# A change to a kernel

A Trainium2 kernel in raw Bass for eight cores. Each change is traced through the code before it is run; then its result is given, and at the end why.

## The inputs

From the reference program:

~~~python
D_MODEL = 1024
BATCH = 4
SEQ = 8192
DEPTH = 1
HEAD_DIM = 64
ATTN_HEADS = 8
KV_HEADS = 2
Q_PER_KV = ATTN_HEADS // KV_HEADS
WINDOW = 128
BLOCK = 128
ATTN_WIDTH = ATTN_HEADS * HEAD_DIM
KV_WIDTH = KV_HEADS * HEAD_DIM
POOL_WINDOWS = (2, 4, 8, 16)
POOL_GROUPS = len(POOL_WINDOWS)
POOL_WIDTH = D_MODEL - ATTN_WIDTH
POOL_GROUP_DIM = POOL_WIDTH // POOL_GROUPS
MIX_WIDTH = ATTN_WIDTH + POOL_WIDTH
IN_WIDTH = ATTN_WIDTH + 2 * KV_WIDTH + POOL_WIDTH
D_FF = ((8 * D_MODEL // 3 + 127) // 128) * 128
N_MOD = 9
ALPHA = (2.0 * DEPTH) ** 0.25
BETA = (8.0 * DEPTH) ** -0.25
LN_EPS = 1e-5
NEG_INF = -1e30
kernel_name = "hybrid_swa_sink_pool_macaron_deepnorm_adaln"
def setup_inputs(seed: int = 0) -> dict:
    key = jax.random.key(seed)
    ks = jax.random.split(key, 24)
    L, D, F = DEPTH, D_MODEL, D_FF
    nrm = lambda k, shape, s: jax.random.normal(k, shape, jnp.float32) * s
    col_scale = jnp.concatenate([
        jnp.ones((ATTN_WIDTH + KV_WIDTH,), jnp.float32),
        jnp.full((KV_WIDTH + POOL_WIDTH,), BETA, jnp.float32)])
    return {
        "x": nrm(ks[0], (BATCH, SEQ, D), 1.0),
        "c": nrm(ks[1], (BATCH, D), 1.0),
        "w_ada": nrm(ks[2], (L, D, N_MOD * D), 0.5 * D ** -0.5),
        "b_ada": nrm(ks[3], (L, N_MOD * D), 0.02),
        "ffn1_w_gate": nrm(ks[4], (L, D, F), D ** -0.5),
        "ffn1_w_up": nrm(ks[5], (L, D, F), BETA * D ** -0.5),
        "ffn1_w_down": nrm(ks[6], (L, F, D), BETA * F ** -0.5),
        "ln1_g": 1.0 + nrm(ks[7], (L, D), 0.02),
        "ln1_b": nrm(ks[8], (L, D), 0.02),
        "w_in": nrm(ks[9], (L, D, IN_WIDTH), D ** -0.5) * col_scale,
        "attn_sinks": nrm(ks[10], (L, ATTN_HEADS), 0.5),
        "pool_w_mix": nrm(ks[11], (L, POOL_GROUPS, POOL_GROUP_DIM, POOL_GROUP_DIM), POOL_GROUP_DIM ** -0.5),
        "pool_scale": 1.0 + nrm(ks[12], (L, POOL_WIDTH), 0.1),
        "w_out": nrm(ks[13], (L, MIX_WIDTH, D), BETA * MIX_WIDTH ** -0.5),
        "ln2_g": 1.0 + nrm(ks[14], (L, D), 0.02),
        "ln2_b": nrm(ks[15], (L, D), 0.02),
        "ffn2_w_gate": nrm(ks[16], (L, D, F), D ** -0.5),
        "ffn2_w_up": nrm(ks[17], (L, D, F), BETA * D ** -0.5),
        "ffn2_w_down": nrm(ks[18], (L, F, D), BETA * F ** -0.5),
        "ln3_g": 1.0 + nrm(ks[19], (L, D), 0.02),
        "ln3_b": nrm(ks[20], (L, D), 0.02),
    }
~~~

## The kernel

This version passes the check below. Parts that the changes do not touch are left out, as marked.

~~~python
import numpy as np
import ml_dtypes
from contextlib import ExitStack
import concourse.bass as bass
import concourse.mybir as mybir
from concourse.bass_utils import run_bass_kernel_spmd
F32 = mybir.dt.float32
BF16 = mybir.dt.bfloat16
ALU = mybir.AluOpType
AF = mybir.ActivationFunctionType
D = 1024
FF = 2816
NFC = 22
SEQ = 8192
NOWN = 32
NBLK = 33
TOK_OWN = 4096
ALPHA = 2.0 ** 0.25
LN_EPS = 1e-5
EPS_POST = LN_EPS / (ALPHA * ALPHA)
POOL_WINDOWS = (2, 4, 8, 16)
PG = 2048
NPAGE = 33
GSC = (0.5 / ALPHA, 1.0 / ALPHA, 0.5 / ALPHA)
TILES0 = [[4 * t + i for i in range(4)] for t in range(6)] + [[24 + 3 * t + i for i in range(3)] for t in range(3)]
TILES1 = [[4 * t + i for i in range(4)] for t in range(8)]
MIX_TILES = [[4 * t + 1 + j for j in range(4)] for t in range(8)]
MODS = range(2, 8)
DOT_FC = (3, 4, 7, 8, 11, 12, 15, 16)
class Tally:
    def __init__(self, nc, es, known):
        self.nc, self.es, self.known = nc, es, known
        self.sem, self.value, self.now = {}, {}, {}
    def named(self, name):
        if name not in self.sem:
            self.sem[name] = self.es.enter_context(self.nc.semaphore("s_" + name))
            self.value[name] = 0
        return self.sem[name]
    def up(self, name, key=None, by=1):
        s = self.named(name)
        self.value[name] += by
        assert (name, key) not in self.now, (name, key)
        self.now[name, key] = self.value[name]
        return s, by
    def at(self, name, key=None):
        s = self.named(name)
        return s, (self.known[name, key] if self.known else 1)
class Banks:
    def __init__(self):
        self.stamp, self.clock, self.taken = [0] * 8, 0, [[] for _ in range(8)]
    def pick(self, n):
        best = None
        for b in range(0, 8, n):
            key = max(self.stamp[b:b + n]) + (4 if n == 1 and self.stamp[b] >= 0 and self.stamp[b ^ 1] >= 0 else 0)
            if min(self.stamp[b:b + n]) >= 0 and (best is None or key < best[0]):
                best = (key, b)
        for i in range(best[1], best[1] + n):
            self.stamp[i] = -1
        return best[1]
    def give(self, b, n, *events):
        self.clock += 1
        for i in range(b, b + n):
            self.stamp[i] = self.clock
            self.taken[i] = list(events)
def gu_page(f, fc):
    return fc if f == 0 else (11 + fc if fc < 8 else 14 + fc if fc < 19 else fc)
def dn_page(f, fc):
    return 22 + fc // 2 if f == 0 else fc // 2
def dn_off(f, fc):
    return (22 * PG if f == 0 else 0) + fc * D
def row_steps(f, t, fc):
    tiles = TILES0 if f == 0 else TILES1
    if t + 1 == len(tiles) or (f == 0 and t == 1):
        return []
    first, step = (10, 3) if (f, t) == (0, 0) else (8, 3) if (f, t) == (1, 0) else (5, 4)
    j, ph = divmod(fc - first, step)
    return [("r%d" % (ph + 1), tiles[t + 1][j])] if fc >= first and ph < 2 and j < len(tiles[t + 1]) else []
# ... lines 78 to 90 left out
def down_steps(f, t, b, h):
    blks = (TILES0 if f == 0 else TILES1)[t]
    if f == 1:
        return ([("p3", blks[b - 1])] if b else []) if h == 0 else [("p1", blks[b]), ("p2", blks[b])]
    if h == 0:
        return [("p3", blks[b - 1]), ("p4", blks[b - 1])] if b else []
    if t == len(TILES0) - 1 and b == len(blks) - 1:
        return [("p5", blks[b - 1]), ("p6", blks[b - 1])]
    return [("p5", blks[b - 1]), ("p1", blks[b]), ("p6", blks[b - 1]), ("p2", blks[b])] if b else [("p1", blks[b]), ("p2", blks[b])]
def seam_steps(n):
    return {0: [("p1", 32), ("p2", 32)], 1: [("p3", 32), ("p4", 32)], 2: [("p5", 32), ("p6", 32)]}.get(n, [])
def row_slot(j):
    return 4 - j % 2
def row_ends(blks):
    return [[b for j, b in enumerate(blks) if j % 2 == i][-1] for i in range(2)]
def stat_slot(f, blk, second):
    if (f, blk) == (0, 32):
        return 6 + second
    k = [b.index(blk) for b in (TILES0 if f == 0 else TILES1) if blk in b][0]
    return 2 * (k % 2) + second
def mix_slot(n):
    return (n + 3) % 5
def e_slot(n):
    return n % 2 + (2 if n < 2 else 0)
def raw_slot(T):
    return min(T, 1) + 2
PLAN = [([("k", 4)], [("q", 0), ("q", 1)]), ([("q", 2), ("q", 3)], []), ([("v", 0)], [("v", 1)]), ([("v", 2)], [("v", 3)])]
CASTS = {n: [("g", (n + 4) % 17)] for n in range(15)}
CASTS.update({20: [("g", 17)], 23: [("g", 2)], 25: [("g", 3)], 24: [("g", 18)], 26: [("g", 21)], 28: [("d", i) for i in range(5)], 30: [("g", 19)],
              31: [("g", 20), ("d", 9), ("d", 10)]})
def build_program():
    known, spot = {}, {}
    build_once(known, spot)
    return build_once(known, spot)
def build_once(known, spot):
    nc = bass.Bass("TRN2", target_bir_lowering=False)
    def din(name, shape, dt=F32):
        return nc.dram_tensor(name, list(shape), dt, kind="ExternalInput").ap()
# ... lines 129 to 133 left out
    wdn_d = [din(f"wdn{f}", [NFC, 128, D]) for f in range(2)]
    lng_d = [din(f"lng{i}", [1, D]) for i in range(3)]
    lnb_d = [din(f"lnb{i}", [1, D]) for i in range(3)]
    w_in_d = din("w_in", [128, 8 * 1280])
    w_out_d = din("w_out", [8, 128, D])
    wmixT_d = din("wmixT", [128, 4 * 128])
    small_d = din("small", [128, 9])
    ident_d = din("ident", [128, 128], BF16)
    masks_d = din("masks", [128, 3 * 128], BF16)
    amat_d = din("amat", [128, 12 * 128], BF16)
    out_c = nc.dram_tensor("out_c", [NOWN, 128, D], F32, kind="ExternalOutput").ap()
    scr_x1 = nc.dram_tensor("scr_x1", [NBLK, 128, D], F32).ap()
    scr_x2 = nc.dram_tensor("scr_x2", [NOWN, 128, D], F32).ap()
    scr_n = [nc.dram_tensor(f"scr_n{i}", [NBLK, 128, D], BF16).ap() for i in range(3)]
    scr_g = [nc.dram_tensor(f"scr_g{i}", [1, D], F32).ap() for i in range(3)]
    with ExitStack() as es:
        tally = Tally(nc, es, known)
        up, at = tally.up, tally.at
        bank = Banks()
        def sb(name, shape, dt=F32):
            return es.enter_context(nc.sbuf_tensor("t_" + name, list(shape), dt))
        W = sb("W", [128, NPAGE * PG], BF16)
# ... lines 156 to 173 left out
        mhalf = sb("mhalf", [128, 1])
        mv = sb("mv", [128, 8, 2])
        rs = sb("rs", [128, 8, 2])
        ps = es.enter_context(nc.psum_tensor("ps", [128, 8, 512], F32))
        aT = aTt[:].rearrange("p (f n) -> p f n", n=512)
        nrow = [nn[:, i * D:(i + 1) * D] for i in range(3)]
        nwide = nn[:, 0:2 * D].bitcast(F32)
        def turned(v):
            return v.rearrange("p (j k n) -> p k j n", j=4, n=32)
        def pair(b):
            return ps[:, b:b + 2, :].rearrange("p a n -> p (a n)")
        def page(p, n=1):
            return W[:, p * PG:(p + n) * PG]
        AO = 5120
        E_v = [v.rearrange("p (j k n) -> p j k n", j=2, k=2)
               for v in [aTt[:, AO + i * 2048:AO + 2048 + i * 2048] for i in range(2)] + [page(17), page(18)]]
        attn_v = [aTt[:, 9216 + i * 512:9728 + i * 512].rearrange("p (c n) -> p c n", n=128) for i in range(2)]
        pool_v = [aTt[:, 10240 + i * 512:10752 + i * 512].rearrange("p (c n) -> p c n", n=128) for i in range(2)]
        vp = W[:, 9 * PG:9 * PG + 6 * 640].rearrange("p (s n) -> p s n", n=640)
        kT = W[:, 19 * PG:19 * PG + 1024].rearrange("p (s n) -> p s n", n=128)
        amat = W[:, 20 * PG:20 * PG + 1536].rearrange("p (s n) -> p s n", n=128)
        masks = W[:, 20 * PG + 1536:20 * PG + 1920].rearrange("p (s n) -> p s n", n=128)
        qT = [page(21).rearrange("p (c n) -> p c n", n=512), nn[:, 0:2 * D].rearrange("p (c n) -> p c n", n=512)]
        win_v = page(0, 5).rearrange("p (k n) -> p k n", n=1280)
        wo_v = page(5, 4).rearrange("p (c n) -> p c n", n=D)
        den = sgt[:].rearrange("p a n -> p (a n)").bitcast(F32)
        x0_v = [aTt[:, 11264 - 2048 * (i + 1):11264 - 2048 * i].bitcast(F32) for i in range(4)]
        n0_v = [nrow[0], nrow[1], nrow[2], aTt[:, 0:D]]
        stage = [page(17 + j).bitcast(F32) for j in range(16)]
        x2_v = [page(p).bitcast(F32) for p in (31, 32)]
        H = [v.rearrange("p (g k n) -> p g k n", k=8, n=32) for v in (hT[:], nrow[2], page(11, 2), page(13, 2))]
        halo = W[:, 19 * PG + 1024:20 * PG].rearrange("p (k n) -> p k n", k=8)
        mixed_v = [v.rearrange("p (k n) -> p k n", k=8) for v in (page(15, 2), page(11, 2), hT[:], aTt[:, 0:4096])]
        def mod_v(T):
            return halo if T < 0 else mixed_v[T if T < 2 else 2 + T % 2]
        gspot = [(lng[:], "lng"), (lnb[:], "lnb"), (gate[:], "gate"), (nwide, "nwide")]
        last0 = len(TILES0) - 1
        def tensor(e):
            def take(n):
                b = bank.pick(n)
                for name, key in bank.taken[b] + (bank.taken[b + 1] if n == 2 and bank.taken[b + 1] != bank.taken[b] else []):
                    e.wait_ge(*at(name, key))
                return b
            def gateup(f, t, fc, T, rows_wait=None):
# ... lines 218 to 228 left out
                else:
                    for gu in range(2):
                        for kc in range(8):
                            o = p * PG + gu * 1024 + kc * 128
                            ins = e.matmul(ps[:, b + gu, 0:T], lhsT=W[:, o:o + 128], rhs=H[0][:, 0:T // 32, kc, :], start=(kc == 0), stop=(kc == 7))
                ins.then_inc(*up("gateup", (f, t, fc)))
                bank.give(b, 2, ("act", (f, t, fc)))
            def down(f, b, h, k, lo, hi):
                for fc in range(lo, hi):
                    o = dn_off(f, fc) + h * 512
                    ins = e.matmul(ps[:, k, :], lhsT=aT[:, fc, b * 128:(b + 1) * 128], rhs=W[:, o:o + 512], start=(fc == 0), stop=(fc == NFC - 1))
                return ins
            def proj_qk(T, c, nb=4):
                b = take(1)
                spot["qk", T, c] = b
                if c == 4 and T < 1:
                    e.wait_ge(*at("w_in"))
                if c == 4:
                    if T > 0:
                        e.wait_ge(*at("h_act", ("mix", T, 7 if T == 1 else 6)))
                        if T > 1:
                            e.wait_ge(*at("h_dve", ("mix", T, 7)))
                    else:
                        e.wait_ge(*(at("h_dve", ("mix", T, 7)) if T < 0 else at("h_act", ("mix", T, 7))))
                n = nb * 128
                for kc in range(8):
                    ins = e.matmul(ps[:, b, 0:n], lhsT=win_v[:, kc, c * 128:(c + 1) * 128], rhs=mod_v(T)[:, kc, :], start=(kc == 0), stop=(kc == 7))
                ins.then_inc(*up("proj", (T, c)))
                bank.give(b, 1, ("qk", (T, c)))
            def proj_v(T, j, blk):
                b = take(2)
                spot["v", blk] = b
                for kc in range(8):
                    for h in range(2):
                        ins = e.matmul(ps[:, b + h, 0:320], lhsT=mod_v(T)[:, kc, j * 128:(j + 1) * 128], rhs=win_v[:, kc, 640 + h * 320:960 + h * 320],
                                       start=(kc == 0), stop=(kc == 7))
                ins.then_inc(*up("values", blk))
                bank.give(b, 2, ("vcopy", blk))
            def scores(n):
# ... lines 268 to 272 left out
                for jj in range(2):
                    sl = (n - 1 + jj) % 8
                    b = take(2)
                    spot["sc", n, jj] = b
                    for kv in range(2):
                        ins = e.matmul(ps[:, b + kv, :].rearrange("p (c q) -> p c q", c=4), lhsT=kT[kv * 64:(kv + 1) * 64, sl, :],
                                       rhs=qT[qb][kv * 64:(kv + 1) * 64, :, (n % 4) * 128:(n % 4 + 1) * 128], start=True, stop=True)
                    ins.then_inc(*up("scores", (n, jj)))
                    bank.give(b, 2, ("exp", (n, jj)))
            def attend(n):
                gb, ie = n + 1, e_slot(n)
                sp_, sc_ = (gb - 1) % 6, gb % 6
                b = take(2)
                spot["at", n] = b
                e.wait_ge(*at("mask", (n, 1)))
                for jj in range(2):
                    for kv in range(2):
                        ins = e.matmul(ps[kv * 64:(kv + 1) * 64, b + 1, :], lhsT=ones[:], rhs=E_v[ie][:, jj, kv, :], start=(jj == 0), stop=(jj == 1))
                ins.then_inc(*up("denom", n))
                e.wait_ge(*at("vcopy", gb))
                for jj, sl in ((0, sp_), (1, sc_)):
                    for kv in range(2):
                        ins = e.matmul(ps[kv * 64:(kv + 1) * 64, b, :], lhsT=vp[:, sl, kv * 64:(kv + 1) * 64], rhs=E_v[ie][:, jj, kv, :],
                                       start=(jj == 0), stop=(jj == 1))
                ins.then_inc(*up("numer", n))
                b2 = take(1)
                spot["pool", n] = b2
                if n == 0:
                    e.wait_ge(*at("mix_ld", "masks"))
                a0 = 8 if n == 0 else 4
                for g in range(4):
                    e.matmul(ps[:, b2, g * 128:(g + 1) * 128], lhsT=vp[:, sp_, 128 + g * 128:256 + g * 128], rhs=amat[:, g, :], start=True, stop=False)
                    ins = e.matmul(ps[:, b2, g * 128:(g + 1) * 128], lhsT=vp[:, sc_, 128 + g * 128:256 + g * 128], rhs=amat[:, a0 + g, :],
                                   start=False, stop=True)
                ins.then_inc(*up("pools", n))
                bank.give(b2, 1, ("pcopy", n))
                bank.give(b, 2, ("attn", n))
            def mix_out(n):
                b = take(2)
                spot["out", n] = b
                e.wait_ge(*at("pcopy", n))
                e.wait_ge(*at("attn", n))
                if n == 0:
                    e.wait_ge(*at("fold", 7))
                for h in range(2):
                    for c in range(8):
                        l = attn_v[n % 2][:, c, :] if c < 4 else pool_v[n % 2][:, c - 4, :]
                        ins = e.matmul(ps[:, b + h, :], lhsT=l, rhs=wo_v[:, c, h * 512:(h + 1) * 512], start=(c == 0), stop=(c == 7))
                ins.then_inc(*up("mixed", n))
                bank.give(b, 2, ("resid", ("mix", n)))
            def fold(c):
                b = take(2)
                spot["fold", c] = b
                if c == 0:
                    e.wait_ge(*at("wmix", 3))
                e.wait_ge(*at(f"xld{c % 3}", ("fold", c)))
                for h in range(2):
                    ins = e.matmul(ps[:, b + h, :], lhsT=xs[3][:, c * 128:(c + 1) * 128], rhs=xs[c % 3][:, h * 512:(h + 1) * 512], start=True, stop=True)
                ins.then_inc(*up("folded", c))
                bank.give(b, 2, ("fold", c))
            def seam(b, h):
                if (b, h) == (0, 0):
                    proj_qk(-1, 4, 1)
                    proj_v(-1, 0, 0)
                    proj_qk(0, 4)
                elif (b, h) == (0, 1):
                    proj_qk(0, 0)
                    proj_qk(0, 1)
                elif (b, h) == (1, 0):
                    proj_qk(0, 2)
                    proj_qk(0, 3)
                    proj_v(0, 0, 1)
                elif (b, h) == (1, 1):
                    scores(0)
                    proj_v(0, 1, 2)
                elif (b, h) == (2, 0):
                    scores(1)
                    proj_v(0, 2, 3)
            e.wait_ge(*at("const", "small"))
            e.wait_ge(*at("rows0", 3))
            for q in range(2):
# ... lines 354 to 356 left out
                for j in range(4):
                    kc = 4 * q + j
                    for i in range(4):
                        ins = e.transpose(out=tv[:, j, i * 128:(i + 1) * 128], in_=n0_v[i][:, kc * 128:(kc + 1) * 128], identity=ident[:])
                ins.then_inc(*up("turned", q))
                bank.give(b, 2, ("h_act", ("ffn", 0, 0, 4 * q + 1)), ("h_dve", ("ffn", 0, 0, 4 * q + 3)))
            for f, tiles in ((0, TILES0), (1, TILES1)):
# ... lines 364 to 431 left out
        def scalar(e):
            def silu(f, t, fc):
                T = len((TILES0 if f == 0 else TILES1)[t]) * 128
                i, b = fc % 2, spot.get(("gu", f, t, fc), 0)
                e.wait_ge(*at("gateup", (f, t, fc)))
                if fc >= 2:
                    e.wait_ge(*at("act", (f, t, fc - 2)))
                elif t:
                    e.wait_ge(*at("act", (f, t - 1, NFC - 2 + fc)))
                e.activation(out=sgt[:, i, 0:T], in_=ps[:, b, 0:T], func=AF.Silu).then_inc(*up("silu", (f, t, fc)))
            def modulate(stage, mi, hb, nb, kcs):
                for kc in kcs:
                    v = H[hb][:, 0:4 * nb, kc, :]
                    e.wait_ge(*at(f"hT{hb}", stage + (3,)))
                    e.activation(out=v, in_=v, func=AF.Identity, scale=msc[:, 3 * mi + 1, kc:kc + 1],
                                 bias=msc[:, 3 * mi, kc:kc + 1]).then_inc(*up("h_act", stage + (kc,)))
            def mix_modulate(T, kcs):
                k = raw_slot(T)
                e.wait_ge(*at(f"hT{k}", ("mix", T, 3)))
                if T == 2:
                    e.wait_ge(*at("gateup", (0, last0, 21)))
                elif T == 3:
                    e.wait_ge(*at("down", (0, last0, 2, 1)))
                elif T > 3:
                    e.wait_ge(*at("values", 4 * T - 4))
                for kc in kcs:
                    e.activation(out=mod_v(T)[:, kc, :].rearrange("p (g n) -> p g n", n=32), in_=H[k][:, :, kc, :], func=AF.Identity,
                                 scale=msc[:, 4, kc:kc + 1], bias=msc[:, 3, kc:kc + 1]).then_inc(*up("h_act", ("mix", T, kc)))
            def store_row(f, blk, k):
                e.wait_ge(*at("flip", ("row", f, blk)))
                e.dma_start(out=scr_n[2 * f][blk], in_=xs[k][:].bitcast(BF16)[:, 0:D]).then_inc(*up(f"rst{k}", (f, blk), 16))
            def sums(i, x, d, tag):
                e.activation(out=d, in_=x, func=AF.Identity, accum_out=ss[:, i, 0:1]).then_inc(*up("s_sum", tag))
                e.wait_ge(*at("s_sum", tag))
                e.activation(out=ss[:, i, 0:1], in_=ss[:, i, 0:1], func=AF.Copy, scale=-1.0 / D).then_inc(*up("s_mean", tag))
                e.wait_ge(*at("s_mean", tag))
                e.activation(out=d, in_=x, func=AF.Square, bias=ss[:, i, 0:1], accum_out=ss[:, i, 1:2]).then_inc(*up("s_sq", tag))
            def normed(i, x, d, tag):
                e.wait_ge(*at("s_root", tag))
                e.activation(out=ss[:, i, 3:4], in_=ss[:, i, 0:1], func=AF.Copy, scale=ss[:, i, 2:3]).then_inc(*up("s_off", tag))
                e.wait_ge(*at("s_off", tag))
                return e.activation(out=d, in_=x, func=AF.Identity, scale=ss[:, i, 2:3], bias=ss[:, i, 3:4])
            def qk(T, c, nb=4):
                b = spot.get(("qk", T, c), 0)
                e.wait_ge(*at("proj", (T, c)))
                if c < 4:
                    if T == 0 and c == 0:
                        e.wait_ge(*at("gateup", (0, last0, 21)))
                    if T == 1 and c == 0:
                        for i in range(2):
                            e.wait_ge(*at(f"nxt{TILES0[last0][i] % 2}", TILES0[last0][i]))
                    e.activation(out=qT[T % 2][:, c, :], in_=ps[:, b, :], func=AF.Copy).then_inc(*up("qk", (T, c)))
                else:
                    s = 7 if T < 0 else 4 * T % 8
                    e.activation(out=kT[:, s:s + nb, :].rearrange("p s n -> p (s n)"), in_=ps[:, b, 0:nb * 128],
                                 func=AF.Copy).then_inc(*up("qk", (T, c)))
            def values(blk):
                b = spot.get(("v", blk), 0)
                e.wait_ge(*at("values", blk))
                e.activation(out=vp[:, blk % 6, :].rearrange("p (a n) -> p a n", n=320), in_=ps[:, b:b + 2, 0:320],
                             func=AF.Copy if blk else AF.Identity, scale=1.0 if blk else small[:, 8:9]).then_inc(*up("vcopy", blk))
            def exps(n):
                for jj in range(2):
                    b = spot.get(("sc", n, jj), 0)
                    e.wait_ge(*at("scores", (n, jj)))
                    if n >= 4:
                        e.wait_ge(*at("numer", n - 2))
                    e.activation(out=E_v[e_slot(n)][:, jj, :, :], in_=ps[:, b:b + 2, :], func=AF.Exp, scale=0.125).then_inc(*up("exp", (n, jj)))
            def attend(n):
                b2 = spot.get(("pool", n), 0)
                e.wait_ge(*at("pools", n))
                if n >= 2:
                    e.wait_ge(*at("mixed", n - 2))
                e.activation(out=pool_v[n % 2].rearrange("p c q -> p (c q)"), in_=ps[:, b2, :], func=AF.Copy).then_inc(*up("pcopy", n))
                e.wait_ge(*at("den", n))
                e.activation(out=den, in_=den, func=AF.Ln).then_inc(*up("logden", n))
                e.wait_ge(*at("logden", n))
                e.activation(out=den, in_=den, func=AF.Exp, scale=-1.0).then_inc(*up("recip", n))
            def mix_scale(n):
                k, s = mix_slot(n), n % 4
                e.wait_ge(*at("centre", ("mix", n)))
                e.wait_ge(*at("root", ("mix", n)))
                e.activation(out=xs[k][:], in_=xs[k][:], func=AF.Copy, scale=rs[:, s, 1:2]).then_inc(*up("scaled", n))
            def seam(b, h):
                if (b, h) == (0, 0):
                    qk(-1, 4, 1)
                    values(0)
                    qk(0, 4)
                elif (b, h) == (0, 1):
                    qk(0, 0)
                    qk(0, 1)
                elif (b, h) == (1, 0):
                    qk(0, 2)
                    qk(0, 3)
                    values(1)
                    mix_modulate(1, range(4))
                elif (b, h) == (1, 1):
                    exps(0)
                    values(2)
                    mix_modulate(1, range(4, 8))
                elif (b, h) == (2, 0):
# ... lines 533 to 536 left out
            e.wait_ge(*at("c_ld"))
            e.activation(out=crow[:], in_=crow[:], func=AF.Silu).then_inc(*up("c_silu"))
            for i in range(4):
                e.wait_ge(*at(f"x0_{i}", "first"))
                sums(i, x0_v[i], n0_v[i], ("first", i))
            for i in range(4):
                normed(i, x0_v[i], n0_v[i], ("first", i)).then_inc(*up("rows0", i))
            e.wait_ge(*at("const", "small"))
            e.activation(out=small[:, 0:4], in_=small[:, 0:4], func=AF.Exp).then_inc(*up("sinkexp"))
            e.wait_ge(*at("modrow", 0))
            e.wait_ge(*at("modrow", 1))
# ... lines 548 to 627 left out
        def vector(e):
            def act(f, t, fc):
                T = len((TILES0 if f == 0 else TILES1)[t]) * 128
                b = spot.get(("gu", f, t, fc), 0)
                e.wait_ge(*at("silu", (f, t, fc)))
                if (f, t) == (0, 1) and fc in (6, 10, 14, 18):
                    e.wait_ge(*at(f"tst{(fc - 6) // 4}"))
                e.tensor_tensor(out=aT[:, fc, 0:T], in0=ps[:, b + 1, 0:T], in1=sgt[:, fc % 2, 0:T], op=ALU.mult).then_inc(*up("act", (f, t, fc)))
            def sums(x, s, tag):
                for h in range(2):
                    ins = e.bn_stats(out=stt[:, s, h, :], in_=x[:, h * 512:(h + 1) * 512])
                ins.then_inc(*up("sums", tag))
            def meanvar(s, eps, tag):
                e.wait_ge(*at("sums", tag))
                e.bn_aggr(out=mv[:, s, :], in_=stt[:, s, :, :].rearrange("p a s -> p (a s)")).then_inc(*up("mean", tag))
                e.wait_ge(*at("mean", tag))
                e.tensor_scalar_add(out=rs[:, s, 0:1], in0=mv[:, s, 1:2], scalar1=eps).then_inc(*up("var", tag))
            def centre(x, s, g, tag):
                e.wait_ge(*at("mean", tag))
                e.scalar_tensor_tensor(out=x, in0=x, scalar=mv[:, s, 0:1], in1=g, op0=ALU.subtract, op1=ALU.mult).then_inc(*up("centre", tag))
            def normalise(x, s, tag):
                if spare:
                    e.wait_ge(*at("flip", spare[-1]))
                e.tensor_scalar(out=nrow[2], in0=x, scalar1=mv[:, s, 0:1], scalar2=rs[:, s, 1:2], op0=ALU.subtract,
                                op1=ALU.mult).then_inc(*up("norm", tag))
            def flip(d, tag):
                e.wait_ge(*(at("norm_s", tag[1]) if tag[0] == "third" else at("norm", tag)))
                e.transpose(out=turned(d), in_=nrow[2].rearrange("p (k j n) -> p k j n", j=4, n=32)).then_inc(*up("flip", tag))
                spare.append(tag)
            spare = []
            def dot(v, j):
                r, kk = divmod(j, 8)
                e.scalar_tensor_tensor(out=v, in0=v, scalar=1.0, in1=crow[:], op0=ALU.mult, op1=ALU.mult,
                                       accum_out=msc[:, r, kk:kk + 1]).then_inc(*up("dot", j))
# ... lines 662 to 677 left out
            def step(f, t, kind, blk):
                if kind in ("r1", "r2"):
                    j = (TILES0 if f == 0 else TILES1)[t + 1].index(blk)
                    k, s, tag = row_slot(j), 4 + j, ("row", f, blk)
                    if kind == "r1":
                        e.wait_ge(*at(f"xld{k}", tag))
                        sums(xs[k][:], s, tag)
                        meanvar(s, LN_EPS, tag)
                    else:
                        e.wait_ge(*at("root", tag))
                        if (f, t, j) == (0, 0, 0):
                            e.wait_ge(*at("turned", 1))
                        normalise(xs[k][:], s, tag)
                        flip(xs[k][:].bitcast(BF16)[:, 0:D], tag)
                    return
                if kind == "held":
                    return
                tiles = TILES0 if f == 0 else TILES1
                k = [b.index(blk) for b in tiles if blk in b][0]
                x = xs[k][:]
                s, tag = stat_slot(f, blk, kind > "p3"), ("post" if kind < "p4" else "next", f, blk)
                if kind == "p1":
                    e.wait_ge(*(at("held", blk) if f == 0 and blk < 4 else at("resid", (f, blk))))
                    sums(x, s, tag)
                elif kind == "p2":
                    meanvar(s, EPS_POST, tag)
                    if blk == 0:
                        e.wait_ge(*at("lng", 0 if f == 0 else 2))
                    centre(x, s, lng[:], tag)
                elif kind == "p3":
                    e.wait_ge(*at("root", tag))
                    e.wait_ge(*at("centre", tag))
                    if blk == 0:
                        e.wait_ge(*at("lnb", 0 if f == 0 else 2))
                    e.scalar_tensor_tensor(out=x, in0=x, scalar=rs[:, s, 1:2], in1=lnb[:], op0=ALU.mult, op1=ALU.add).then_inc(*up("post", (f, blk)))
                elif kind == "p4":
                    e.wait_ge(*at("post", (f, blk)))
                    sums(x, s, tag)
                elif kind == "p5":
                    meanvar(s, LN_EPS, tag)
                else:
                    e.wait_ge(*at("root", tag))
                    if blk == TILES0[last0][0]:
                        e.wait_ge(*at("h_dve", ("mix", -1, 7)))
                    normalise(x, s, tag)
                    if blk == 32:
                        e.wait_ge(*at("xst2", ("x1", 32)))
                        flip(x.bitcast(BF16)[:, 0:D], tag)
                    else:
                        if blk >= 2:
                            e.wait_ge(*at(f"nxt{blk % 2}", blk - 2))
                        flip(nrow[blk % 2], tag)
            def modulate(stage, mi, hb, nb, kcs):
                for kc in kcs:
                    v = H[hb][:, 0:4 * nb, kc, :]
                    e.wait_ge(*at(f"hT{hb}", stage + (3,)))
                    e.tensor_scalar(out=v, in0=v, scalar1=msc[:, 3 * mi + 1, kc:kc + 1], scalar2=msc[:, 3 * mi, kc:kc + 1], op0=ALU.mult,
                                    op1=ALU.add).then_inc(*up("h_dve", stage + (kc,)))
            def mix_modulate(T, kcs):
                k = raw_slot(T)
# ... lines 738 to 746 left out
                for kc in kcs:
                    e.tensor_scalar(out=mod_v(T)[:, kc, :].rearrange("p (g n) -> p g n", n=32), in0=H[k][:, :, kc, :], scalar1=msc[:, 4, kc:kc + 1],
                                    scalar2=msc[:, 3, kc:kc + 1], op0=ALU.mult, op1=ALU.add).then_inc(*up("h_dve", ("mix", T, kc)))
            def mask(n):
                for jj in range(2):
                    if n == 0 and jj == 0:
                        e.wait_ge(*at("mix_ld", "masks"))
                    mi = 0 if jj else (2 if n == 0 else 1)
                    v = E_v[e_slot(n)][:, jj, :, :].rearrange("p k (c q) -> p (k c) q", q=128)
                    e.wait_ge(*at("exp", (n, jj)))
                    e.tensor_tensor(out=v, in0=v, in1=masks[:, mi, :].unsqueeze(1).to_broadcast([128, 8, 128]), op=ALU.mult).then_inc(*up("mask", (n, jj)))
            def denom(n):
                b = spot.get(("at", n), 0)
                e.wait_ge(*at("denom", n))
                if n == 0:
                    e.wait_ge(*at("sinkexp"))
                e.tensor_tensor(out=den.rearrange("p (c q) -> p c q", c=4), in0=ps[:, b + 1, :].rearrange("p (c q) -> p c q", c=4),
                                in1=small[:, 0:4].unsqueeze(2).to_broadcast([128, 4, 128]), op=ALU.add).then_inc(*up("den", n))
            def attn(n):
                b = spot.get(("at", n), 0)
                e.wait_ge(*at("numer", n))
                e.wait_ge(*at("recip", n))
                if n >= 2:
                    e.wait_ge(*at("mixed", n - 2))
                e.tensor_tensor(out=attn_v[n % 2].rearrange("p c q -> p (c q)"), in0=ps[:, b, :], in1=den, op=ALU.mult).then_inc(*up("attn", n))
            def mix_sums(n):
                e.wait_ge(*at("resid", ("mix", n)))
                sums(xs[mix_slot(n)][:], n % 4, ("mix", n))
                meanvar(n % 4, EPS_POST, ("mix", n))
            def mix_centre(n):
                if n == 0:
                    e.wait_ge(*at("c_ln"))
                centre(xs[mix_slot(n)][:], n % 4, crow[:], ("mix", n))
            def mix_resid(n):
                k, b = mix_slot(n), spot.get(("out", n), 0)
                e.wait_ge(*at("mixed", n))
                e.wait_ge(*at(f"xld{k}", ("mix", n)))
                e.tensor_tensor(out=xs[k][:], in0=pair(b), in1=xs[k][:], op=ALU.add).then_inc(*up("resid", ("mix", n)))
            def seam(b, h):
                if (b, h) == (1, 1):
                    mask(0)
                elif (b, h) == (2, 0):
                    mask(1)
# ... lines 790 to 800 left out
            for q in range(2):
# ... lines 802 to 804 left out
                for j in range(2, 4):
                    kc = 4 * q + j
                    e.tensor_scalar(out=H[0][:, :, kc, :], in0=tv[:, j, :].rearrange("p (g n) -> p g n", n=32), scalar1=msc[:, 1, kc:kc + 1], scalar2=msc[:, 0, kc:kc + 1], op0=ALU.mult,
                                    op1=ALU.add).then_inc(*up("h_dve", ("ffn", 0, 0, kc)))
            for f, tiles in ((0, TILES0), (1, TILES1)):
                for t, blks in enumerate(tiles):
# ... lines 811 to 849 left out
                    for b in range(len(blks)):
                        k = spot.get(("dn", f, t, b), 0)
                        for h in range(2):
# ... lines 853 to 857 left out
                            if h == 1:
                                e.wait_ge(*at(f"xld{b}", ("res", f, blks[b])))
                                e.wait_ge(*at("gated", (f, t, b, 1)))
                                e.tensor_tensor(out=xs[b][:], in0=pair(k), in1=xs[b][:], op=ALU.add).then_inc(*up("resid", (f, blks[b])))
                            if f == 0 and t == last0:
                                seam(b, h)
                            for kind, blk in down_steps(f, t, b, h):
                                step(f, t, kind, blk)
                if f == 1:
                    step(1, 7, "p3", 31)
                    break
                denom(0)
                attn(0)
                for n in range(NOWN):
                    t, i = divmod(n, 4)
                    if n:
                        mix_sums(n - 1)
                    if n + 2 < NOWN:
                        mask(n + 2)
                    if t == 7:
                        act(1, 0, 2 * i)
                    if n + 1 < NOWN:
                        if t == 7:
                            e.wait_ge(*at("act", (1, 0, 2 * i)))
                        denom(n + 1)
                    if n:
                        mix_centre(n - 1)
                    if n + 1 < NOWN:
                        attn(n + 1)
                    if t == 7:
                        act(1, 0, 2 * i + 1)
                    mix_resid(n)
                    for kind, blk in seam_steps(n):
                        step(0, last0, kind, blk)
                    if 8 <= n < 24:
                        j, ph = divmod(n - 8, 4)
                        if ph == 2:
                            e.wait_ge(*at(f"x2ld{j % 2}", j))
# ... lines 896 to 907 left out
        def gpsimd(e):
            def cast_gu(f, fc):
                p = gu_page(f, fc)
                e.dma_start(out=page(p), in_=wgu_d[f][fc]).then_inc(*up(f"page{p}", f, 16))
            def cast_dn(f, i):
                p = dn_page(f, 2 * i)
                e.dma_start(out=page(p).rearrange("p (c n) -> p c n", n=D),
                            in_=wdn_d[f][2 * i:2 * i + 2].rearrange("c p n -> p c n")).then_inc(*up(f"page{p}", f, 16))
            def root(s, tag):
                e.wait_ge(*at("var", tag))
                e.tensor_tensor(out=rs[:, s, 1:2], in0=rs[:, s, 0:1], in1=mhalf[:], op=ALU.pow).then_inc(*up("root", tag))
            def first_root(i, tag):
                e.wait_ge(*at("s_sq", tag))
                e.tensor_scalar(out=ss[:, i, 1:2], in0=ss[:, i, 1:2], scalar1=1.0 / D, scalar2=LN_EPS, op0=ALU.mult,
                                op1=ALU.add).then_inc(*up("s_var", tag))
                e.wait_ge(*at("s_var", tag))
                e.tensor_tensor(out=ss[:, i, 2:3], in0=ss[:, i, 1:2], in1=mhalf[:], op=ALU.pow).then_inc(*up("s_root", tag))
            def step(f, t, kind, blk):
                if kind == "r1":
                    root(4 + (TILES0 if f == 0 else TILES1)[t + 1].index(blk), ("row", f, blk))
                if kind == "held":
                    if blk == 0:
                        e.wait_ge(*at("gate", "gate0"))
                    e.wait_ge(*at("raw", blk))
                    e.tensor_tensor(out=xs[blk][:], in0=xs[blk][:], in1=gate[:], op=ALU.mult).then_inc(*up("held_g", blk))
                    e.wait_ge(*(at("xld4", ("held", blk)) if blk else at("nwide", "x")))
                    e.wait_ge(*at("held_g", blk))
                    e.tensor_tensor(out=xs[blk][:], in0=xs[blk][:], in1=xs[4][:] if blk else nwide, op=ALU.add).then_inc(*up("held", blk))
                if kind[0] != "p":
                    return
                k = [b.index(blk) for b in (TILES0 if f == 0 else TILES1) if blk in b][0]
                if kind == "p2":
                    root(stat_slot(f, blk, 0), ("post", f, blk))
                elif kind == "p3":
                    e.wait_ge(*at("post", (f, blk)))
                    e.dma_start(out=scr_x1[blk] if f == 0 else out_c[blk], in_=xs[k][:]).then_inc(*up(f"xst{k}", ("x1" if f == 0 else "out", blk), 16))
                elif kind == "p5":
                    root(stat_slot(f, blk, 1), ("next", f, blk))
                elif kind == "p6":
                    e.wait_ge(*at("flip", ("next", f, blk)))
                    e.dma_start(out=scr_n[1][blk], in_=xs[2][:].bitcast(BF16)[:, 0:D] if blk == 32 else nrow[blk % 2]).then_inc(*up(
                        "nxt_last" if blk == 32 else f"nxt{blk % 2}", blk, 16))
            def mix_finish(n):
                k = mix_slot(n)
                e.wait_ge(*at("scaled", n))
                if n == 0:
                    e.wait_ge(*at("gate", "lnb1"))
                e.tensor_tensor(out=xs[k][:], in0=xs[k][:], in1=gate[:], op=ALU.add).then_inc(*up("shifted", n))
                e.wait_ge(*at("shifted", n))
                e.dma_start(out=scr_x2[n], in_=xs[k][:]).then_inc(*up(f"xst{k}", ("x2", n), 16))
            def cast_mix(n):
                for kind, i in CASTS.get(n, ()):
                    if kind == "d":
                        if i == 0:
                            e.wait_ge(*at("values", 32))
                        if i == 9:
                            e.wait_ge(*at("pools", 31))
                        cast_dn(1, i)
                        continue
# ... lines 967 to 973 left out
                    elif i in (6, 7):
                        e.wait_ge(*at("numer", i - 6))
                    elif i == 8:
                        e.wait_ge(*at("down", (0, last0, 2, 1)))
                    elif i in (17, 18):
                        e.wait_ge(*at(f"r2st{i - 17}", i - 15))
                    elif i == 19:
                        e.wait_ge(*at("scores", (31, 1)))
                    elif i == 20:
                        e.wait_ge(*at("pools", 31))
                        e.wait_ge(*at("mask", (31, 1)))
                    elif i == 21:
                        e.wait_ge(*at("scores", (27, 1)))
                    cast_gu(1, i)
            e.wait_ge(*at("consts"))
            for i in range(4):
                first_root(i, ("first", i))
            e.wait_ge(*at("ada12"))
            for fc in range(NFC):
# ... lines 993 to 1038 left out
            def load_h(stage, a, blks, hb):
                n = len(blks)
                s = scr_n[a][blks[0]:blks[0] + n].rearrange("b (i a) c -> a (b i) c", i=4)
                for j in range(4):
                    e.dma_start(out=H[hb][32 * j:32 * j + 32, 0:4 * n].rearrange("p g k n -> p g (k n)"),
                                in_=s[:, :, 256 * j:256 * j + 256]).then_inc(*up(f"hT{hb}", stage + (j,), 16))
            def row_load(f, t, j):
                blk = (TILES0 if f == 0 else TILES1)[t + 1][j]
                k = row_slot(j)
                e.dma_start(out=xs[k][:], in_=x_c[blk] if f == 0 else scr_x2[blk]).then_inc(*up(f"xld{k}", ("row", f, blk), 16))
            def left(f, blk):
                k = [b.index(blk) for b in (TILES0 if f == 0 else TILES1) if blk in b][0]
                e.wait_ge(*at(f"xst{k}", ("x1" if f == 0 else "out", blk)))
                if blk == 32:
                    e.wait_ge(*at("nxt_last", 32))
                elif f == 0:
                    e.wait_ge(*at("norm", ("next", 0, blk)))
            def res_load(f, b, blk):
                e.dma_start(out=xs[b][:], in_=x_c[blk] if f == 0 else scr_x2[blk]).then_inc(*up(f"xld{b}", ("res", f, blk), 16))
            def ada_load(t, j):
                a = 8 * (t + 1) + j
                e.dma_start(out=xs[j % 3][:], in_=adaT[a]).then_inc(*up(f"xld{j % 3}", ("ada", a), 16))
            def gate_out(i):
                to = scr_g[i].rearrange("o (k q j) -> (o k) q j", q=4, j=32)
                e.wait_ge(*at("gturned", i))
                for q in range(4):
                    e.dma_start(out=to[:, q, :], in_=gsT[32 * q:32 * q + 8, :]).then_inc(*up("scg", (i, q), 16))
# ... lines 1066 to 1181 left out
            def mix_load(n):
                k = mix_slot(n)
                if n >= 5:
                    e.wait_ge(*at(f"xst{k}", ("x2", n - 5)))
                elif n >= 2:
                    left(0, TILES0[last0][n - 2])
                else:
                    e.wait_ge(*at("fold", 3 if n == 0 else 7))
                e.dma_start(out=xs[k][:], in_=scr_x1[n + 1]).then_inc(*up(f"xld{k}", ("mix", n), 16))
# ... lines 1191 to 1261 left out
_NC_CACHE = {}
# ... lines 1263 to 1267 left out
    gen = np.zeros((2, 4, 128, 128), np.float32)
    first = np.zeros((4, 128, 128), np.float32)
# ... lines 1270 to 1282 left out
def kernel(x, c, w_ada, b_ada, ffn1_w_gate, ffn1_w_up, ffn1_w_down, ln1_g, ln1_b,
# ... lines 1284 to 1290 left out
    bf = ml_dtypes.bfloat16
    cur, prev, gen, first = _consts()
    def gu(wg, wu):
        a = np.stack([f32(wg[0]), f32(wu[0])]).reshape(2, 8, 128, NFC, 128)
        return np.ascontiguousarray(a.transpose(3, 2, 0, 1, 4)).reshape(NFC, 128, PG)
# ... lines 1296 to 1319 left out
    for core in range(8):
        b, half = core // 2, core % 2
        own = x[b, half * TOK_OWN:(half + 1) * TOK_OWN]
        halo = x[b, TOK_OWN - 128:TOK_OWN] if half == 1 else x[b, 0:128]
        m = dict(shared)
        m["x_c"] = np.concatenate([halo, own], axis=0).reshape(NBLK, 128, D)
        m["c_row"] = c[b:b + 1]
        sm = small.copy()
        sm[:, 8] = float(half)
        m["small"] = sm
        m["masks"] = np.concatenate([cur, prev, prev * half], axis=1).astype(bf)
        am = np.concatenate([gen[0], gen[1], gen[1] if half else first], axis=0)
        m["amat"] = np.ascontiguousarray(am.transpose(1, 0, 2)).reshape(128, 12 * 128).astype(bf)
        in_maps.append(m)
    res = run_bass_kernel_spmd(nc, in_maps, core_ids=list(range(8)))
    out = np.empty((4, SEQ, D), np.float32)
    for core in range(8):
        b, half = core // 2, core % 2
        out[b, half * TOK_OWN:(half + 1) * TOK_OWN] = np.asarray(res.results[core]["out_c"], dtype=np.float32).reshape(TOK_OWN, D)
    return out
~~~

## The check

Each version is built for the chip and then run in the instruction-level simulator with its race detector on. The run must end, and the outputs must be finite and agree with the reference within bounds. A version can fail by a data race, a semaphore race, a deadlock, NaN or inf, wrong values, a read of memory that it has not written, or a refusal by the build. The simulator fills memory that was never written with NaN and refuses most reads of bytes that still belong to an earlier tile.

## Change 1, to the kernel above

~~~diff
--- before.py
+++ after.py
@@ -140,7 +140,7 @@
     small_d = din("small", [128, 9])
     ident_d = din("ident", [128, 128], BF16)
     masks_d = din("masks", [128, 3 * 128], BF16)
-    amat_d = din("amat", [128, 12 * 128], BF16)
+    amat_d = din("amat", [128, 8 * 144], BF16)
     out_c = nc.dram_tensor("out_c", [NOWN, 128, D], F32, kind="ExternalOutput").ap()
     scr_x1 = nc.dram_tensor("scr_x1", [NBLK, 128, D], F32).ap()
     scr_x2 = nc.dram_tensor("scr_x2", [NOWN, 128, D], F32).ap()
@@ -180,6 +180,8 @@
         nwide = nn[:, 0:2 * D].bitcast(F32)
         def turned(v):
             return v.rearrange("p (j k n) -> p k j n", j=4, n=32)
+        def pooled(b):
+            return ps[:, b:b + 2, 0:288].rearrange("p a (c q) -> p a c q", c=2)
         def pair(b):
             return ps[:, b:b + 2, :].rearrange("p a n -> p (a n)")
         def page(p, n=1):
@@ -191,7 +193,8 @@
         pool_v = [aTt[:, 10240 + i * 512:10752 + i * 512].rearrange("p (c n) -> p c n", n=128) for i in range(2)]
         vp = W[:, 9 * PG:9 * PG + 6 * 640].rearrange("p (s n) -> p s n", n=640)
         kT = W[:, 19 * PG:19 * PG + 1024].rearrange("p (s n) -> p s n", n=128)
-        amat = W[:, 20 * PG:20 * PG + 1536].rearrange("p (s n) -> p s n", n=128)
+        amat = W[:, 20 * PG:20 * PG + 1152].rearrange("p (s n) -> p s n", n=144)
+        tail_v = [W[:, 20 * PG + 1152 + i * 128:20 * PG + 1280 + i * 128].bitcast(F32) for i in range(2)]
         masks = W[:, 20 * PG + 1536:20 * PG + 1920].rearrange("p (s n) -> p s n", n=128)
         qT = [page(21).rearrange("p (c n) -> p c n", n=512), nn[:, 0:2 * D].rearrange("p (c n) -> p c n", n=512)]
         win_v = page(0, 5).rearrange("p (k n) -> p k n", n=1280)
@@ -279,6 +282,18 @@
                                        rhs=qT[qb][kv * 64:(kv + 1) * 64, :, (n % 4) * 128:(n % 4 + 1) * 128], start=True, stop=True)
                     ins.then_inc(*up("scores", (n, jj)))
                     bank.give(b, 2, ("exp", (n, jj)))
+            def pools(n):
+                b2 = take(2)
+                spot["pool", n] = b2
+                if n < 0:
+                    e.wait_ge(*at("mix_ld", "masks"))
+                    e.wait_ge(*at("vcopy", 0))
+                for g in range(4):
+                    lo = 128 if n < 0 else 0
+                    ins = e.matmul(ps[:, b2 + g // 2, g % 2 * 144 + lo:g % 2 * 144 + 144], lhsT=vp[:, (n + 1) % 6, 128 + g * 128:256 + g * 128],
+                                   rhs=amat[:, g + (4 if n == 0 else 0), lo:144], start=True, stop=True)
+                ins.then_inc(*up("pools", n))
+                bank.give(b2, 2, ("ptail", n), ("tcopy", n)) if n >= 0 else bank.give(b2, 2, ("tcopy", n))
             def attend(n):
                 gb, ie = n + 1, e_slot(n)
                 sp_, sc_ = (gb - 1) % 6, gb % 6
@@ -295,22 +310,13 @@
                         ins = e.matmul(ps[kv * 64:(kv + 1) * 64, b, :], lhsT=vp[:, sl, kv * 64:(kv + 1) * 64], rhs=E_v[ie][:, jj, kv, :],
                                        start=(jj == 0), stop=(jj == 1))
                 ins.then_inc(*up("numer", n))
-                b2 = take(1)
-                spot["pool", n] = b2
-                if n == 0:
-                    e.wait_ge(*at("mix_ld", "masks"))
-                a0 = 8 if n == 0 else 4
-                for g in range(4):
-                    e.matmul(ps[:, b2, g * 128:(g + 1) * 128], lhsT=vp[:, sp_, 128 + g * 128:256 + g * 128], rhs=amat[:, g, :], start=True, stop=False)
-                    ins = e.matmul(ps[:, b2, g * 128:(g + 1) * 128], lhsT=vp[:, sc_, 128 + g * 128:256 + g * 128], rhs=amat[:, a0 + g, :],
-                                   start=False, stop=True)
-                ins.then_inc(*up("pools", n))
-                bank.give(b2, 1, ("pcopy", n))
+                pools(n)
                 bank.give(b, 2, ("attn", n))
             def mix_out(n):
                 b = take(2)
                 spot["out", n] = b
                 e.wait_ge(*at("pcopy", n))
+                e.wait_ge(*at("ptail", n))
                 e.wait_ge(*at("attn", n))
                 if n == 0:
                     e.wait_ge(*at("fold", 7))
@@ -338,6 +344,7 @@
                 elif (b, h) == (0, 1):
                     proj_qk(0, 0)
                     proj_qk(0, 1)
+                    pools(-1)
                 elif (b, h) == (1, 0):
                     proj_qk(0, 2)
                     proj_qk(0, 3)
@@ -497,12 +504,21 @@
                     if n >= 4:
                         e.wait_ge(*at("numer", n - 2))
                     e.activation(out=E_v[e_slot(n)][:, jj, :, :], in_=ps[:, b:b + 2, :], func=AF.Exp, scale=0.125).then_inc(*up("exp", (n, jj)))
+            def tails(n):
+                b2 = spot.get(("pool", n), 0)
+                e.wait_ge(*at("pools", n))
+                if n >= 1:
+                    e.wait_ge(*at("ptail", n - 1))
+                e.activation(out=tail_v[n % 2].rearrange("p (a c q) -> p a c q", a=2, c=2), in_=pooled(b2)[:, :, :, 128:144],
+                             func=AF.Copy).then_inc(*up("tcopy", n))
             def attend(n):
                 b2 = spot.get(("pool", n), 0)
                 e.wait_ge(*at("pools", n))
                 if n >= 2:
                     e.wait_ge(*at("mixed", n - 2))
-                e.activation(out=pool_v[n % 2].rearrange("p c q -> p (c q)"), in_=ps[:, b2, :], func=AF.Copy).then_inc(*up("pcopy", n))
+                e.activation(out=pool_v[n % 2].rearrange("p (a c) q -> p a c q", a=2)[:, :, :, 16:128], in_=pooled(b2)[:, :, :, 16:128],
+                             func=AF.Copy).then_inc(*up("pcopy", n))
+                tails(n)
                 e.wait_ge(*at("den", n))
                 e.activation(out=den, in_=den, func=AF.Ln).then_inc(*up("logden", n))
                 e.wait_ge(*at("logden", n))
@@ -520,6 +536,7 @@
                 elif (b, h) == (0, 1):
                     qk(0, 0)
                     qk(0, 1)
+                    tails(-1)
                 elif (b, h) == (1, 0):
                     qk(0, 2)
                     qk(0, 3)
@@ -769,6 +786,13 @@
                 if n >= 2:
                     e.wait_ge(*at("mixed", n - 2))
                 e.tensor_tensor(out=attn_v[n % 2].rearrange("p c q -> p (c q)"), in0=ps[:, b, :], in1=den, op=ALU.mult).then_inc(*up("attn", n))
+            def ptail(n):
+                b2 = spot.get(("pool", n), 0)
+                e.wait_ge(*at("tcopy", n))
+                if n >= 2:
+                    e.wait_ge(*at("mixed", n - 2))
+                e.tensor_tensor(out=pool_v[n % 2].rearrange("p (a c) q -> p a c q", a=2)[:, :, :, 0:16], in0=pooled(b2)[:, :, :, 0:16],
+                                in1=tail_v[(n - 1) % 2].rearrange("p (a c q) -> p a c q", a=2, c=2), op=ALU.add).then_inc(*up("ptail", n))
             def mix_sums(n):
                 e.wait_ge(*at("resid", ("mix", n)))
                 sums(xs[mix_slot(n)][:], n % 4, ("mix", n))
@@ -867,6 +891,7 @@
                     step(1, 7, "p3", 31)
                     break
                 denom(0)
+                ptail(0)
                 attn(0)
                 for n in range(NOWN):
                     t, i = divmod(n, 4)
@@ -883,6 +908,7 @@
                     if n:
                         mix_centre(n - 1)
                     if n + 1 < NOWN:
+                        ptail(n + 1)
                         attn(n + 1)
                     if t == 7:
                         act(1, 0, 2 * i + 1)
@@ -1328,8 +1354,9 @@
         sm[:, 8] = float(half)
         m["small"] = sm
         m["masks"] = np.concatenate([cur, prev, prev * half], axis=1).astype(bf)
-        am = np.concatenate([gen[0], gen[1], gen[1] if half else first], axis=0)
-        m["amat"] = np.ascontiguousarray(am.transpose(1, 0, 2)).reshape(128, 12 * 128).astype(bf)
+        after = gen[0][:, :, 0:16]
+        am = np.concatenate([np.concatenate([gen[1], after], axis=2), np.concatenate([gen[1] if half else first, after], axis=2)], axis=0)
+        m["amat"] = np.ascontiguousarray(am.transpose(1, 0, 2)).reshape(128, 8 * 144).astype(bf)
         in_maps.append(m)
     res = run_bass_kernel_spmd(nc, in_maps, core_ids=list(range(8)))
     out = np.empty((4, SEQ, D), np.float32)
~~~

### Trace

1. The diff, hunk by hunk.
 - `amat_d` becomes [128, 8 * 144].
 - `pooled(b)` views two PSUM banks as (a=2, c=2, q=144).
 - `amat` covers 1152 columns of page 20. `tail_v` is two fp32 views at columns 1152 and 1280 of that page.
 - Tensor gets `pools(n)`, with two banks and one matmul per group. It replaces the one-bank block in `attend`. `mix_out` also waits `ptail`, and the seam at (0, 1) adds `pools(-1)`.
 - Scalar: `tails`, a `pcopy` of columns 16:128, and `tails(-1)` at the seam.
 - Vector: `ptail`, called before `attn(0)` and before each `attn(n + 1)`.
 - Host: `am` is rebuilt as 8 matrices of 144 columns.

2. Values. Do the 144 columns give the old sum? The old block n was vp[n] times gen[0] plus vp[n+1] times gen[1], with `first` in place of gen[1] on half 0 at n = 0. `pools(n)` now reads slot (n+1)%6; columns 0:128 are the in-block part and 128:144 are gen[0][:, :, 0:16] for the next block. The largest window is 16, so a previous block reaches only the first 15 tokens. The bodies that fill gen are left out (`_consts`), but that window bounds them. At n = 0 the index is 4+g, the half-dependent set, with the same `after` columns. At n = -1 the slot is 0, index g, `lo` = 128. On half 0, `values(0)` scales by `small[:, 8:9]` = 0, so the halo tail is zero. Sum preserved.

3. PSUM shapes. Group g lands in bank b2 + g//2 at column 0 or 144, ending at 288 of 512. Each matmul is a group by itself (`start=True, stop=True`). The Trainium skill's PSUM page says `first_mm` clears bits and not data, so the second group in a bank does not disturb the first. `pools(-1)` writes 128:144 and 272:288, exactly what `tails(-1)` reads. No unwritten PSUM is touched.

4. Operand forms. `ptail` has one PSUM input and one SBUF input, within the limit for VectorE. All operands start at partition 0. Its patterns have three free dims, as do the `flip` outputs ("p k j n"). `tail_v` is 128 bf16 columns, 64 fp32 = 2·2·16; its start is 4-byte aligned. The end, 1408, is below the masks at 1536.

5. `tail_v` order. `tails(-1)` writes index 1, `tails(0)` index 0, `tails(1)` index 1 after waiting `ptail(0)`, which read index 1. For middle n = 10: `tails(10)` writes index 0; its last reader is `ptail(9)`, reading (9-1)%2 = 0, and `at("ptail", n - 1)` is waited. In the other direction, `ptail(n)` waits `tcopy(n)`, a count of n+2 on the one semaphore, so `tcopy(n-1)` is included. For n = 31: `tails(31)` writes 1, `ptail(31)` reads 0. Consistent.

6. Bank release. Is `pcopy` missing from `give`'s events? `bank.give(b2, 2, ("ptail", n), ("tcopy", n))` omits it, but `ptail` waits `tcopy`, and `tails(n)` follows `pcopy` on ScalarE, whose queue the PSUM page calls strict FIFO. Increment order alone is not stated there; the count leans on in-order completion, just as the `("h_act", ..., 4 * q + 1)` release covers kc 4q. `mix_out` also waits `pcopy` by name. ScalarE and VectorE do not share these banks at one time, since `ptail` starts only after `tcopy`.

7. `pool_v`. `pcopy` writes 16:128 and `ptail` 0:16 of each group, disjoint. Both wait `mixed(n-2)`, and `mix_out(n)` waits both. At n = 0 the bytes are aT chunks 20 and 21; `pools(0)` follows the seam's down matmuls on TensorE, and both writers are behind it.

8. Deadlock. ScalarE's `tails(n+1)` waits `ptail(n)`, which VectorE issues one trip earlier, before `attn(n)`. `ptail(n)` needs `tcopy(n)` (placed before the Ln of n) and `mixed(n-2)`, already required by `attn(n)`. At n = 31, `tails(31)` needs `ptail(30)` from trip 29. In bank rotation, `pools` is given just before `attend`'s pair, and the latter is freed by `attn(n)`, the very next vector op; with four pairs and oldest-first choice, the extra dependence sits next to an existing one. The TensorE main loop is left out, so this is not fully traced.

9. The earlier read. `pools(-1)` waits `mix_ld` "masks" and `vcopy` 0. On ScalarE `values(0)` precedes `qk(0, 0)`, and `tails(-1)` comes after `qk(0, 1)`, matching TensorE's order. The load that raises `mix_ld` is in left-out sync lines, so when it is issued, and whether its destination follows the new `amat` view, cannot be read here.

10. Page 20's next owner. `gu_page(1, 20)` = 20, so `cast_gu(1, 20)` overwrites the whole page, `tail_v` included. Its printed waits are `at("pools", 31)` and `at("mask", (31, 1))`. Those covered amat and masks. But `tails(31)` writes index 1 after `pools(31)`, and `ptail(31)` reads index 0 after that. Are these ordered against the cast? Not by those two waits.

11. Step 10 continued: an order could come from where GpSimd stands. `CASTS[31]` holds the cast. On VectorE, trip 30 runs `ptail(31)`, then `attn(31)` (which waits `recip(31)`, behind `tails(31)`), and trip 31 opens with `mix_sums(30)`. So if GpSimd runs `root` for ("mix", 30) or `mix_finish(30)` before `cast_mix(31)`, its wait on "var" or "scaled" puts both accesses first. If only `mix_finish(29)` precedes, `centre` 29 comes just before `ptail(31)` and the race is real. The GpSimd main loop is left out. VectorE's trip opens with the work of n-1, and a matching GpSimd trip would too, which favours the closed case without proving it.

12. Remaining semaphores. "pools" gains key -1, counted first on the same engine; every waiter takes its value from `known`, so `at("pools", 31)` shifts with it. "tcopy" and "ptail" each have one incrementing engine. The vp slots: slot (n+1)%6 is read by `pools(n)` and later by `attend(n+1)` as `sp_`, so reuse by `values` is no earlier than before. "d" 9 still waits `pools(31)`, the last read of vp.

13. Weighing. Arithmetic, PSUM layout, the two-deep tail buffer and `pool_v` all close on printed lines. The riskiest new access is `tail_v` on page 20 against `cast_gu(1, 20)`; no printed wait names it, and only the trip order through `mix_sums(30)` after `attn(31)` would close it. The forecast leans to a pass, with a data race on page 20 as the main alternative.

Verdict before the run: it passes the check (chance of passing: 57 in 100).

### Result

The version failed with a data race.

~~~text
RaceCondition: Single-core race (core 0)
WRITE(t_W) without proper synchronization with prior op READ(t_W) which is DVE instruction #1345, but this WRITE is only synchronized with DVE instructions through #1344. The current op is SDMA packets on SWDGE queue 0 (qPoolDynamic) engines 0,1,2,3,4,5,6,7,8,9,10,11,12,13,14,15 (#160 on engine 0).
Prior Instruction I-17108 : DVE TensorTensor out=[dt.bfloat16@t_aT_set+10752:[[11264, 128], [128, 4], [1, 16]]] in=[dt.float32@ps_set+1024:[[4096, 128], [512, 2], [144, 2], [1, 16]], dt.float32@t_W_set+21056:[[33792, 128], [1, 64]]] op=AluOpType.add  update:S[s_ptail]++1
Current Instruction I-19085 :  PL DMACopy out=[dt.bfloat16@t_W_set+40960:[[67584, 128], [1, 2048]]] in=[dt.float32@wgu1_set+5242880:[[2048, 128], [1, 2048]]] queue=qPoolDynamic mode=Copy oob_is_err=True cce_op=AluOpType.bypass single_packet=False ant_dge_precooked=False  update:S[s_page20]+=16
~~~

## Trying a fix

Step 10 names the fault. DVE #1345 is `ptail(31)`: `t_W` offset 21056 in fp32 is `tail_v[0]` on page 20. The DMA is `cast_gu(1, 20)`, ordered only through #1344, before that read. The cast must wait for `ptail` 31, which also covers `tails(31)`.

~~~diff
--- before.py
+++ after.py
@@ -1008,4 +1008,5 @@
                     elif i == 20:
                         e.wait_ge(*at("pools", 31))
+                        e.wait_ge(*at("ptail", 31))
                         e.wait_ge(*at("mask", (31, 1)))
                     elif i == 21:
~~~

The wait puts the cast after the last read of `tail_v[0]` and, through `tcopy` 31, after the last write of `tail_v[1]`. The new risk is a deadlock. `ptail(31)` needs `tcopy` 31 and `mixed` 29, and `centre` 30 only follows it on VectorE, so no root of block 30 can hold it up. A second race hidden behind this one, in lines left out, is the remaining doubt, and a small one. Chance of passing: 91 in 100.

The patched version passed the check.

The run confirms the added wait, found no further race and met no deadlock; the patched version was not run on a chip. The wait on `ptail` 31 cures the fault. It gives up the overlap of this cast, and of the two behind it in `CASTS[31]`, with the end of block 31's pooling. The kept `at("pools", 31)` is now redundant, since `ptail(31)` comes after `tcopy` 31. The printed lines show no other place to mend.

## Why change 1 failed

A page may be overwritten only after its last reader and its last writer; the rule comes from the code and the message. Before the change page 20 held only amat and masks, so the two waits covered every reader. A chip is exposed too (not run): the Trainium skill's DMA page says a DMA's waits happen on the issuing sequencer before dispatch, so block 31's first 16 pooled columns could be built from weights.

The trace in hindsight. Step 11 went wrong. Step 10 had already found the exact pair and that neither printed wait orders it. Step 11 even described the losing case, "`centre` 29 comes just before `ptail(31)`", which fits the message. It then supposed that GpSimd's trip mirrors VectorE's, which "favours the closed case".

The message speaks against that; the printed waits do not decide it. Had `mix_finish(30)` or the root of block 30 preceded the cast, VectorE would already be past `attn(31)`, hence past `recip(31)` and `pools(31)` on ScalarE's path. The wait `at("pools", 31)` for page 20 would then be idle. That is no hint that the trip order does not reach so far: the wait is idle behind `mix_finish(29)` as well, since `mix_scale(29)` follows `attend(31)`, which waits `pools` 31, on ScalarE; `at("mask", (31, 1))` is idle there too, and the wait of "d" 9 only repeats the one that ("g", 20) makes before it in `CASTS[31]`.

Step 13 therefore weighed an unprinted order above a missing printed one. The counts in steps 3, 4, 5 and 8 hold on recount. Step 7 has a slip that changes nothing: at n = 0 only `pool_v[0]` is written, which is aT chunk 20; chunk 21 is `pool_v[1]`, first written at n = 1.

To carry over. When a change puts a new buffer in spare columns of a page that is later overwritten, recheck the overwriting DMA's waits against the new buffer's last reader and writer. An explicit wait there may hint that program order alone does not cover the page, but it can also be idle.
